# A change to a kernel

A Trainium2 kernel in Tile for eight cores. Each change is traced through the code before it is run; then its result is given, and at the end why.

## The inputs

From the reference program:

~~~python
D_MODEL = 1024
BATCH = 1
SEQ = 256
DEPTH = 2
N_HEADS = 16
HEAD_DIM = D_MODEL // N_HEADS
N_KV_GROUPS = 4
HEADS_PER_GROUP = N_HEADS // N_KV_GROUPS
N_BRANCH = 3
CMP_LEN = 32
CMP_STRIDE = 16
CMP_HIDDEN = 4 * HEAD_DIM
SLC_LEN = 64
SLC_TOP_N = 16
WINDOW = 512
Q_BLOCK = 64
D_FF = 2816
CONV_WIDTH = 3
RMS_EPS = 1e-6
NEG_INF = -1e30
FORCE_SCORE = 1e30
kernel_name = "yoco_shortconv_nsa_macaron_trunk"
_drawn_inputs = setup_float32
def setup_float32(seed: int = 0) -> dict:
    key = jax.random.key(0)
    ks = jax.random.split(key, 20)
    f32 = jnp.float32
    D = D_MODEL
    n_a = DEPTH // 2
    n_b = DEPTH - n_a
    kv_cols = N_BRANCH * 2 * N_KV_GROUPS * HEAD_DIM
    def dense(k, shape, fan_in):
        return jax.random.normal(k, shape, f32) * fan_in ** -0.5
    def small(k, shape, s):
        return jax.random.normal(k, shape, f32) * s
    return {
        "x": jax.random.normal(ks[0], (BATCH, SEQ, D), f32),
        "c": jax.random.normal(ks[1], (BATCH, D), f32),
        "ada_w": dense(ks[2], (DEPTH, D, 9 * D), D),
        "ada_b": small(ks[3], (DEPTH, 9 * D), 0.01),
        "norm_g": 1.0 + small(ks[4], (DEPTH, 3, 2, D), 0.05),
        "ffn_w_in": dense(ks[5], (DEPTH, 2, D, 2 * D_FF), D),
        "ffn_w_out": dense(ks[6], (DEPTH, 2, D_FF, D), D_FF),
        "a_w_in": dense(ks[7], (n_a, D, 3 * D), D),
        "a_conv": dense(ks[8], (n_a, CONV_WIDTH, D), CONV_WIDTH),
        "a_w_out": dense(ks[9], (n_a, D, D), D),
        "kv_norm_g": 1.0 + small(ks[10], (D,), 0.05),
        "kv_ada_w": dense(ks[11], (D, 2 * D), D),
        "kv_ada_b": small(ks[12], (2 * D,), 0.01),
        "kv_w": dense(ks[13], (D, kv_cols), D),
        "cmp_pos": small(ks[14], (2, CMP_LEN, HEAD_DIM), 0.1),
        "cmp_w1": dense(ks[15], (2, CMP_LEN * HEAD_DIM, CMP_HIDDEN), CMP_LEN * HEAD_DIM),
        "cmp_w2": dense(ks[16], (2, CMP_HIDDEN, HEAD_DIM), CMP_HIDDEN),
        "b_w_in": dense(ks[17], (n_b, D, N_HEADS * HEAD_DIM + N_BRANCH * N_HEADS), D),
        "b_w_out": dense(ks[18], (n_b, N_HEADS * HEAD_DIM, D), N_HEADS * HEAD_DIM),
    }
def setup_float32(seed=0):
    import zlib
    import numpy as np
    out = dict(_drawn_inputs(seed))
    spreads = {}
    factors = {'ada_b': 2.838, 'kv_norm_g': 3.079, 'kv_ada_b': 8.0, 'cmp_pos': 9.158}
    for name, (base, spread) in spreads.items():
        noise = np.random.default_rng([zlib.crc32(name.encode()), seed]).standard_normal(out[name].shape)
        drawn = base * np.exp(spread * noise) if base else spread * noise
        out[name] = jnp.asarray(drawn.astype(out[name].dtype))
    for name, factor in factors.items():
        out[name] = (out[name] * factor).astype(out[name].dtype)
    return out
def setup_inputs():
    return {k: jnp.asarray(v).astype(jnp.bfloat16) for k, v in setup_float32(0).items()}
~~~

## The kernel

This version passes the check below.

~~~python
import math
import concourse.bass as bass
from concourse import mybir
BF = mybir.dt.bfloat16
F32 = mybir.dt.float32
ALU = mybir.AluOpType
ACT = mybir.ActivationFunctionType
AX = mybir.AxisListType
GROUPS = [list(range(8))]
W8 = ("core_a", "core_b", "hbm")
D = 1024
NEG = -1e30
EPS = 1e-6
def input_shard_spec():
    return {
        "ffn_w_out": (None, None, W8, None),
        "a_w_out": (None, W8, None),
        "b_w_out": (None, W8, None),
        "a_conv": (None, None, W8),
        "kv_ada_w": (None, W8),
        "cmp_w1": ("hbm", None, None),
        "cmp_w2": ("hbm", None, None),
        "cmp_pos": ("hbm", None, None),
    }
class K:
    def __init__(self, tc, ins, outs):
        self.tc, self.nc = tc, tc.nc
        full = lambda v: v[tuple(slice(None) for _ in v.shape)]
        self.ins = {k: full(v) for k, v in ins.items()}
        self.out = full(outs[0])
    def t(self, shape, dt, name, pool=None):
        return (pool or self.cp).tile(shape, dt, name=name)
    def ps(self, tag, shape, dt=F32):
        return self.pp[tag].tile(shape, dt, name="ps_" + tag)
    def load(self, out, in_):
        return self.nc.sync.dma_start(out=out, in_=in_)
    def exchange(self, dst, src, pace=0, **pat):
        cc = self.cc
        sem = self.sems.pop(0)
        inc = cc.remote_dma_broadcast_einops(dst, src, remote_sem=sem, **pat)
        if pace and self.queue:
            self.pump(pace, self.nc.gpsimd.nop())
        cc.wait_inc(sem, inc, acquire=[dst])
    def buffers(self):
        self.yr = [[self.t([128, 1024], BF, f"y_rcv{a}{i}") for i in range(2)] for a in range(2)]
        self.hr = [[self.t([128, 8, 8, 16], BF, f"h_rcv{a}{i}") for i in range(2)] for a in range(2)]
        self.kr = [self.t([128, 8, 8, 16], BF, f"k_rcv{a}") for a in range(2)]
        self.mr = {(l, s): self.t([128, 8, 3], F32, f"m_rcv{l}{s}") for l in range(2) for s in range(3)}
        self.mkr = self.t([128, 8, 2], F32, "mk_rcv")
        self.cr = self.t([128, 8, 16], BF, "c_rcv")
        every = self.yr[0] + self.yr[1] + self.hr[0] + self.hr[1] + self.kr + list(self.mr.values()) + [self.mkr, self.cr]
        full = lambda v: v[tuple(slice(None) for _ in v.shape)]
        return [full(v) for v in every]
    def sigmoid(self, out, z, scale=1.0):
        nc = self.nc
        nc.vector.tensor_scalar_max(out, z, -40.0 / scale)
        nc.scalar.activation(out, out, ACT.Exp, scale=-scale)
        nc.scalar.activation(out, out, ACT.Ln, bias=1.0)
        return nc.scalar.activation(out, out, ACT.Exp, scale=-1.0)
    def rsqrt(self, y, ss):
        self.nc.scalar.activation(y, ss, ACT.Ln, scale=1.0 / D, bias=self.eps[:])
        self.nc.scalar.activation(y, y, ACT.Exp, scale=-0.5)
    def load_vecs(self):
        nc, ins = self.nc, self.ins
        v1 = self.t([128, 128], BF, "v1")
        v2 = self.t([128, 128], BF, "v2")
        v3 = self.t([128, 128], BF, "v3")
        rows = lambda ap, n: ap.rearrange(n + " (c q) -> (" + n + " c) q", q=128)
        v0 = self.t([8, 128], BF, "v0")
        self.load(v0[:], rows(ins["c"], "b"))
        self.v = (v0, v1, v2, v3)
    def load_vecs2(self):
        ins = self.ins
        v0, v1, v2, v3 = self.v
        rows = lambda ap, n: ap.rearrange(n + " (c q) -> (" + n + " c) q", q=128)
        self.load(v1[0:96, :], ins["norm_g"].rearrange("l s j (c q) -> (l s j c) q", q=128))
        self.load(v2[0:72, :], rows(ins["ada_b"][0:1], "b"))
    def load_late_vecs(self):
        ins, v3 = self.ins, self.v[3]
        rows = lambda ap, n: ap.rearrange(n + " (c q) -> (" + n + " c) q", q=128)
        for out, in_ in (
            (v3[0:72, :], rows(ins["ada_b"][1:2], "b")),
            (v3[72:80, :], ins["kv_norm_g"].rearrange("(c q) -> c q", q=128)),
            (v3[80:96, :], ins["kv_ada_b"].rearrange("(c q) -> c q", q=128)),
            (v3[96:99, :], ins["a_conv"][0]),
            (v3[99:115, :], ins["cmp_pos"].rearrange("k (j l) d -> (k j) (l d)", l=2)),
        ):
            self.load(out, in_)
    def consts(self):
        nc = self.nc
        ident = self.t([128, 128], BF, "ident")
        nc.gpsimd.memset(ident[:], 0.0)
        nc.gpsimd.affine_select(out=ident[:], in_=ident[:], compare_op=ALU.not_equal, fill=1.0, base=0, pattern=[[-1, 128]], channel_multiplier=1)
        self.ident = ident
        self.eps = self.t([128, 1], F32, "eps")
        nc.vector.memset(self.eps[:], EPS)
        self.ones = self.t([128, 128], BF, "ones")
        nc.vector.memset(self.ones[:], 1.0)
        selr = self.t([128, 16], F32, "selr")
        nc.vector.reduce_sum(selr[:], ident[:].rearrange("p (r j) -> p j r", j=16), axis=AX.X)
        self.identf = self.t([6, 6], F32, "identf")
        nc.vector.tensor_copy(self.identf[:], ident[0:6, 0:6])
        self.sel = self.t([128, 16], BF, "sel")
        nc.vector.tensor_copy(self.sel[:], selr[:])
    def late_consts(self):
        nc = self.nc
        mask = self.t([128, 128], BF, "mask")
        nc.gpsimd.memset(mask[:], 0.0)
        nc.gpsimd.affine_select(out=mask[:], in_=mask[:], compare_op=ALU.is_ge, fill=NEG, base=0, pattern=[[-1, 128]], channel_multiplier=1)
        self.mask = mask
        self.cmask = []
        for a in range(2):
            m = self.t([128, 16], BF, f"cmask{a}")
            nc.gpsimd.memset(m[:], 0.0)
            nc.gpsimd.affine_select(out=m[:], in_=m[:], compare_op=ALU.is_ge, fill=NEG, base=a * 128 - 31, pattern=[[-16, 16]], channel_multiplier=1)
            self.cmask.append(m)
        yield
        self.valid = self.t([128, 1], F32, "valid")
        nc.gpsimd.memset(self.valid[:], 1.0)
        nc.gpsimd.affine_select(out=self.valid[:], in_=self.valid[:], compare_op=ALU.is_ge, fill=0.0, base=-31, pattern=[[0, 1]], channel_multiplier=1)
        it = self.t([128, 544], F32, "iota")
        nc.gpsimd.iota(it[:, 0:256], pattern=[[1, 256]], base=0, channel_multiplier=0, allow_small_or_imprecise_dtypes=True)
        nc.gpsimd.iota(it[:, 256:512], pattern=[[1, 256]], base=0, channel_multiplier=0, allow_small_or_imprecise_dtypes=True)
        nc.gpsimd.iota(it[:, 512:528], pattern=[[16, 16]], base=31, channel_multiplier=0, allow_small_or_imprecise_dtypes=True)
        nc.gpsimd.iota(it[:, 528:544], pattern=[[1, 16]], base=1, channel_multiplier=0, allow_small_or_imprecise_dtypes=True)
        yield
        P = nc.gpsimd
        slope = self.t([128, 16], F32, "slope")
        nc.scalar.activation(slope[:], it[:, 528:544], ACT.Exp, scale=-0.5 * math.log(2.0))
        own = self.t([128, 2], F32, "slope_own")
        nc.vector.tensor_copy(own[:], slope[:, bass.ds(self.pid_v * 2, 2)])
        hi = self.t([128, 2], BF, "slope_hi")
        P.tensor_copy(hi[:], own[:])
        lo = self.t([128, 2], BF, "slope_lo")
        P.tensor_tensor(lo[:], own[:], hi[:], ALU.subtract)
        self.qa, self.ka = [], []
        for j in range(2):
            q = self.t([128, 256], BF, f"qa{j}")
            k = self.t([128, 528], BF, f"ka{j}")
            nc.gpsimd.memset(q[:], 0.0)
            nc.gpsimd.memset(k[:], 0.0)
            r = 64 if j == 0 else 0
            for off, s in ((0, hi), (32, lo)):
                P.tensor_copy(q[r + off:r + off + 1, :], s[r + off:r + off + 1, j:j + 1].to_broadcast([1, 256]))
                P.tensor_copy(k[r + off:r + off + 1, :], it[r + off:r + off + 1, 0:528])
            self.qa.append(q)
            self.ka.append(k)
            yield
    def q(self, us, out, in_):
        self.queue.append((us, out, in_, self.need))
    def pump(self, us, after=None):
        while self.queue and (us > 0 or self.queue[0][3] <= self.hb + 1):
            t, out, in_, _ = self.queue.pop(0)
            i = self.load(out, in_)
            if after is not None:
                self.tc.add_manual_dep(i.ins, after.ins.name, mybir.DependencyInfo(mybir.DependencyClass.Sync, mybir.DependencyReason.DATA), reason="load pacing")
            us -= t
    def load_ada(self, layer, sub):
        w = self.ap_.tile([128, 8, 384], BF, name="ada_w")
        src = self.ins["ada_w"][layer].rearrange("(k p) f -> p k f", p=128)
        for k in range(0, 8, 4):
            self.q(1.2, w[:, k:k + 4], src[:, k:k + 4, bass.ds(self.pid_s * 384 + sub * 3072, 384)])
        self.ada_w[layer, sub] = w
    def load_ffn(self, layer, i):
        nc, ins = self.nc, self.ins
        w = self.ap_.tile([128, 8, 2, 352], BF, name="win")
        src = ins["ffn_w_in"][layer, i].rearrange("(k p) f -> p k f", p=128)
        for g in range(2):
            for k in range(0, 8, 4):
                self.q(1.1, w[:, k:k + 4, g, :], src[:, k:k + 4, bass.ds(self.pid_s * 352 + g * 2816, 352)])
        wo = self.ap_.tile([128, 3, D], BF, name="wout")
        self.q(0.8, wo[:, 0, :], ins["ffn_w_out"][layer, i, 0:128])
        self.q(0.8, wo[:, 1, :], ins["ffn_w_out"][layer, i, 128:256])
        self.q(0.7, wo[0:96, 2, :], ins["ffn_w_out"][layer, i, 256:352])
        return w, wo
    def load_conv(self):
        ins = self.ins
        w = self.t([128, 8, 3, 128], BF, "wconv")
        src = ins["a_w_in"][0].rearrange("(k p) f -> p k f", p=128)
        for j in (1, 2, 0):
            for k in range(0, 8, 4):
                self.q(0.75, w[:, k:k + 4, j, :], src[:, k:k + 4, bass.ds(self.pid_s * 128 + j * 1024, 128)])
        wo = self.t([128, 1, D], BF, "wconvo")
        self.q(0.8, wo[:, 0, :], ins["a_w_out"][0])
        return w, wo
    def load_kv(self):
        ins = self.ins
        wa = self.t([128, 8, 256], BF, "kvada")
        for k in range(0, 8, 4):
            self.q(0.8, wa[:, k:k + 4], ins["kv_ada_w"].rearrange("(k p) f -> p k f", p=128)[:, k:k + 4])
        src = ins["kv_w"].rearrange("(k p) f -> p k f", p=128)
        g = (self.pid_s // 2) * 64
        wk = self.t([128, 8, 2, 64], BF, "wk")
        wv = self.t([128, 8, 2, 64], BF, "wv")
        wc = self.t([128, 8, 64], BF, "wc")
        self.kvq = []
        self.kvq.append((0.8, wc[:], src[:, :, bass.ds(g + (self.pid_s % 2) * 256, 64)]))
        for b in range(2):
            self.kvq.append((0.8, wk[:, :, b, :], src[:, :, bass.ds(g + (b + 1) * 512, 64)]))
            self.kvq.append((0.8, wv[:, :, b, :], src[:, :, bass.ds(g + (b + 1) * 512 + 256, 64)]))
        w1 = self.t([128, 16, 256], BF, "cmpw1")
        for j in range(0, 16, 4):
            self.kvq.append((0.8, w1[:, j:j + 4], ins["cmp_w1"][0].rearrange("(j p) h -> p j h", p=128)[:, j:j + 4]))
        w2 = self.t([128, 2, 64], BF, "cmpw2")
        self.kvq.append((0.2, w2[:], ins["cmp_w2"][0].rearrange("(j p) h -> p j h", p=128)))
        return wa, wk, wv, wc, w1, w2
    def load_nsa(self):
        ins = self.ins
        src = ins["b_w_in"][0].rearrange("(k p) f -> p k f", p=128)
        wq = self.t([128, 8, 128], BF, "wq")
        for k in range(0, 8, 4):
            self.q(0.75, wq[:, k:k + 4], src[:, k:k + 4, bass.ds(self.pid_s * 128, 128)])
        wga = self.t([128, 8, 48], BF, "wga")
        self.q(0.6, wga[:], src[:, :, 1024:1072])
        wo = self.t([128, 1, D], BF, "wnsao")
        self.q(0.8, wo[:, 0, :], ins["b_w_out"][0])
        return wq, wga, wo
    def start_late(self):
        self.vt3 = self.vec(3, 115)
    def matvec(self, w, n):
        p = self.ps("sm", [128, n])
        for i in range(n):
            for k in range(8):
                self.nc.tensor.matmul(p[:, i:i + 1], w[:, k, i * 128:(i + 1) * 128], self.sc[:, k:k + 1], start=(k == 0), stop=(k == 7))
        return p
    def mods(self, layer, sub, pace=0):
        nc = self.nc
        V = nc.vector
        kv = (layer, sub) == (1, 0)
        p = self.matvec(self.ada_w[layer, sub], 3)
        mine = self.t([128, 3], F32, f"modm{layer}{sub}")
        V.tensor_copy(mine[:], p[:])
        every = self.mr[layer, sub]
        self.exchange(every[:], mine[:], 0 if kv else pace, repeat="R p f -> S p R f")
        if kv:
            p = self.matvec(self.w_kv[0], 2)
            mine = self.t([128, 2], F32, "modmk")
            V.tensor_copy(mine[:], p[:])
            self.exchange(self.mkr[:], mine[:], pace, repeat="R p f -> S p R f")
        yield
        m = self.t([128, 24], F32, f"mod{layer}{sub}")
        bias = (self.vt2 if layer == 0 else self.vt3)[:, sub * 24:sub * 24 + 24]
        V.tensor_tensor(m[:], every[:].rearrange("p r f -> p (r f)"), bias, ALU.add)
        gi = ((layer * 3 + sub) * 2) * 8
        A = self.t([128, 8], F32, f"modA{layer}{sub}")
        V.scalar_tensor_tensor(A[:], m[:, 8:16], 1.0, self.vt1[:, gi:gi + 8], ALU.add, ALU.mult)
        gt = self.t([128, 8], F32, f"modG{layer}{sub}")
        V.scalar_tensor_tensor(gt[:], m[:, 16:24], 1.0 if sub == 1 else 0.5, self.vt1[:, gi + 8:gi + 16], ALU.mult, ALU.mult)
        self.M[layer, sub] = A, m[:, 0:8], gt
        if kv:
            m = self.t([128, 16], F32, "modk")
            V.tensor_tensor(m[:], self.mkr[:].rearrange("p r f -> p (r f)"), self.vt3[:, 80:96], ALU.add)
            A = self.t([128, 8], F32, "modAk")
            V.scalar_tensor_tensor(A[:], m[:, 8:16], 1.0, self.vt3[:, 72:80], ALU.add, ALU.mult)
            self.mkv = A, m[:, 0:8]
        yield
    def vec(self, i, n):
        p = self.ps("sm", [128, 128], BF)
        self.nc.tensor.transpose(p[:, 0:n], self.v[i][0:n, :], self.ident[0:n, 0:n])
        o = self.t([128, 128], F32, f"vt{i}")
        self.nc.vector.tensor_copy(o[:, 0:n], p[:, 0:n])
        return o
    def start_c(self):
        c = self.vec(0, 8)
        s = self.t([128, 8], F32, "cs")
        self.sigmoid(s[:], c[:, 0:8])
        self.sc = self.t([128, 8], BF, "sc")
        self.nc.vector.tensor_tensor(self.sc[:], s[:], c[:, 0:8], ALU.mult)
    def start_x(self):
        nc = self.nc
        xf = [self.t([128, D], BF, f"xf{a}") for a in range(2)]
        xo = self.t([32, D], BF, "xo")
        nc.scalar.dma_start(out=xf[0][:], in_=self.ins["x"][0, 0:128])
        self.xf, self.xo = xf, xo
    def start_norm(self, a):
        nc = self.nc
        xa = self.xf[a][:]
        sq = self.wp.tile([128, D], BF, name="x_fin")
        ss = self.t([128, 1], F32, f"x_ss{a}")
        nc.scalar.activation(sq[:], xa, ACT.Square, accum_out=ss[:])
        yield
        r = self.t([128, 1], F32, f"x_r{a}")
        self.rsqrt(r[:], ss[:])
        xn = self.wp.tile([128, D], BF, name="x_out")
        nc.vector.tensor_scalar_mul(xn[:], xa, r[:])
        p = self.ps(("b3", "y0")[a], [128, 8, 128], BF)
        for c in range(8):
            nc.tensor.transpose(p[:, c, :], xn[:, c * 128:(c + 1) * 128], self.ident[:])
        yield
        h = self.t([128, 8, 128], BF, f"xh{a}")
        nc.vector.tensor_copy(h[:, 0:4], p[:, 0:4])
        nc.vector.tensor_copy(h[:, 4:8], p[:, 4:8])
        self.xh.append(h)
        yield
    def start_own(self):
        nc = self.nc
        p = self.ps("sm", [128, 8, 32], BF)
        for c in range(8):
            nc.tensor.transpose(p[:, c, :], self.xo[:, c * 128:(c + 1) * 128], self.ident[0:32, 0:32])
        self.x = []
        for a in range(2):
            x = self.xp[a].tile([128, 8, 16], F32, name=f"x{a}")
            nc.vector.tensor_copy(x[:], p[:, :, 16 * a:16 * a + 16])
            self.x.append(x)
    def start_h(self, a, A, B):
        nc = self.nc
        h = self.hp.tile([128, 8, 128], BF, name="h0")
        self.h0[a] = lambda k: h[:, k, :]
        for c in (0, 2, 1, 4, 3, 6, 5, 7):
            if c % 2 and c < 7:
                nc.scalar.activation(h[:, c, :], self.xh[a][:, c, :], ACT.Identity, scale=A[:, c:c + 1], bias=B[:, c:c + 1])
            else:
                nc.vector.tensor_scalar(h[:, c, :], self.xh[a][:, c, :], A[:, c:c + 1], B[:, c:c + 1], ALU.mult, ALU.add)
    def front_ffn(self, a, h, w, res):
        nc = self.nc
        win = w[0]
        V, S = nc.vector, nc.scalar
        hid = self.wp.tile([128, 3, 128], BF, name="f_h")
        size = (128, 128, 96)
        e = [self.wp.tile([128, 128], F32, name=f"f_e{m}")[0:size[m]] for m in range(3)]
        g = [None] * 3
        gu = [self.wp.tile([128, 128], F32, name=f"f_g{m}")[0:size[m]] for m in range(3)]
        def mm(p, j, m):
            for k in range(8):
                nc.tensor.matmul(p, win[:, k, j, m * 128:m * 128 + size[m]], h(k), start=(k == 0), stop=(k == 7))
        def clamp(m):
            g[m] = self.ps(f"b{m}", [128, 128])[0:size[m]]
            mm(g[m], 0, m)
            V.tensor_scalar_max(gu[m], g[m], -40.0)
        def exp(m):
            S.activation(e[m], gu[m], ACT.Exp, scale=-1.0)
        def ln(m):
            S.activation(e[m], e[m], ACT.Ln, bias=1.0)
        def sig(m):
            S.activation(e[m], e[m], ACT.Exp, scale=-1.0)
        def up(m):
            u = self.ps(("b3", "y1", "b0")[m], [128, 128])[0:size[m]]
            mm(u, 1, m)
            return u
        def gate(m, u):
            V.tensor_tensor(gu[m], gu[m], u, ALU.mult)
        def mul(m):
            V.tensor_tensor(hid[0:size[m], m], e[m], gu[m], ALU.mult)
        clamp(0)
        exp(0)
        clamp(1)
        yield
        ln(0)
        exp(1)
        clamp(2)
        sig(0)
        yield
        ln(1)
        u0 = up(0)
        yield
        exp(2)
        sig(1)
        gate(0, u0)
        u1 = up(1)
        yield
        ln(2)
        mul(0)
        u2 = up(2)
        gate(1, u1)
        yield
        sig(2)
        mul(1)
        yield
        gate(2, u2)
        mul(2)
        yield
        res.extend([(hid[:, 0, :], 128), (hid[:, 1, :], 128), (hid[0:96, 2, :], 96)])
    def front_conv(self, a, h, w, res):
        nc = self.nc
        def mm(p, j):
            for k in range(8):
                nc.tensor.matmul(p, w[0][:, k, j, :], h(k), start=(k == 0), stop=(k == 7))
        if a == 0:
            self.cv = self.t([128, 258], F32, "conv_v")
            nc.vector.memset(self.cv[:, 0:2], 0.0)
        V = nc.vector
        pc = self.ps("b0", [128, 128])
        mm(pc[:], 1)
        cs = self.wp.tile([128, 128], F32, name="c_s")
        nc.scalar.copy(cs[:], pc[:])
        pu = self.ps("b1", [128, 128])
        mm(pu[:], 2)
        o = 128 * a
        v = self.cv
        V.tensor_tensor(v[:, o + 2:o + 130], cs[:], pu[:], ALU.mult)
        yield
        pb = self.ps("b2", [128, 128])
        mm(pb[:], 0)
        y = self.wp.tile([128, 128], F32, name="c_y")
        cw = self.vt3[:, 96:99]
        V.tensor_scalar_mul(y[:], v[:, o:o + 128], cw[:, 0:1])
        yield
        V.scalar_tensor_tensor(y[:], v[:, o + 1:o + 129], cw[:, 1:2], y[:], ALU.mult, ALU.add)
        yield
        V.scalar_tensor_tensor(y[:], v[:, o + 2:o + 130], cw[:, 2:3], y[:], ALU.mult, ALU.add)
        b = self.wp.tile([128, 128], BF, name="c_b")
        V.tensor_tensor(b[:], y[:], pb[:], ALU.mult)
        yield
        self.spin(2)
        res.append((b[:], 128))
    def kv_dup(self):
        nc = self.nc
        wa, wk, wv, wc, w1, w2 = self.w_kv
        self.vtok = self.t([128, 2, 2, 64], BF, "vtok")
        self.kvc = self.t([128, 256], BF, "kvc")
        self.wkd = self.t([128, 8, 2, 2, 64], BF, "wkd")
        self.wcd = self.t([128, 8, 2, 64], BF, "wcd")
        for j in range(2):
            nc.gpsimd.tensor_copy(self.wcd[:, :, j, :], wc[:])
            nc.gpsimd.tensor_copy(self.wkd[:, :, :, j, :], wk[:])
        self.pos = self.t([128, 16], BF, "posb")
        nc.gpsimd.tensor_copy(self.pos[:], self.vt3[:, 99:115])
    def kv_dup2(self):
        self.w2d = self.t([128, 2, 2, 64], BF, "w2d")
        for j in range(2):
            self.nc.gpsimd.tensor_copy(self.w2d[:, :, j, :], self.w_kv[5][:])
    def kv_src(self, a, h):
        nc = self.nc
        o = 128 * a
        pc = self.ps(f"b{a}", [128, 128])
        for k in range(8):
            nc.tensor.matmul(pc[:], self.wcd[:, k].rearrange("p j d -> p (j d)"), h(k), start=(k == 0), stop=(k == 7))
        nc.scalar.copy(self.kvc[0:64, o:o + 128], pc[0:64])
        if a == 0:
            nc.vector.tensor_copy(self.kvc[64:128, 0:127], pc[64:128, 1:128])
        else:
            nc.vector.tensor_copy(self.kvc[64:128, 127:255], pc[64:128])
    def kv_proj(self, a, h):
        nc = self.nc
        wv = self.w_kv[2]
        o = 128 * a
        pk = self.ps("y0" if a == 0 else "b3", [128, 2, 128])
        for b in range(2):
            for k in range(8):
                nc.tensor.matmul(pk[:, b, :], self.wkd[:, k, b].rearrange("p j d -> p (j d)"), h(k), start=(k == 0), stop=(k == 7))
        yield
        pv = self.ps("y1" if a == 0 else "b2", [128, 128])
        for k in range(8):
            nc.tensor.matmul(pv[:], wv[:, k].rearrange("p b d -> p (b d)"), h(k), start=(k == 0), stop=(k == 7))
        yield
        for j in range(2):
            s = slice(64 * j, 64 * j + 64)
            dst = self.ka[j][s, 0:512].rearrange("p (b t) -> p b t", b=2)[:, :, o:o + 128]
            if j == 0:
                nc.vector.tensor_copy(dst, pk[s])
            else:
                nc.scalar.copy(dst, pk[s])
        vT = self.wp.tile([128, 128], BF, name="v_T")
        nc.vector.tensor_copy(vT[:], pv[:])
        yield
        pt = self.ps("sm", [128, 128], BF)
        nc.tensor.transpose(pt[:], vT[:], self.ident[:])
        nc.scalar.copy(self.vtok[:, a].rearrange("p b d -> p (b d)"), pt[:])
        yield
    def kv_cmp(self):
        nc = self.nc
        wa, wk, wv, wc, w1, w2 = self.w_kv
        w2d, pos = self.w2d, self.pos
        pb = self.ps("sm", [128, 2])
        for m in range(2):
            for j in range(16):
                nc.tensor.matmul(pb[:, m:m + 1], w1[:, j, m * 128:(m + 1) * 128], pos[:, j:j + 1], start=(j == 0), stop=(j == 15))
        bias = self.t([128, 2], F32, "cmpb")
        nc.vector.tensor_copy(bias[:], pb[:])
        yield
        ph = self.ps("sm", [128, 2, 16])
        for m in range(2):
            for j in range(16):
                nc.tensor.matmul(ph[:, m, 0:15], w1[:, j, m * 128:(m + 1) * 128], self.kvc[:, 2 * j:2 * j + 225:16], start=(j == 0), stop=(j == 15))
        x = self.t([128, 2, 16], F32, "cmp_x")
        nc.vector.memset(x[:], 0.0)
        for m in range(2):
            nc.vector.tensor_scalar_add(x[:, m, 0:15], ph[:, m, 0:15], bias[:, m:m + 1])
        yield
        x2 = self.t([128, 2, 16], F32, "cmp_x2")
        nc.vector.tensor_tensor(x2[:], x[:], x[:], ALU.mult)
        nc.vector.tensor_scalar(x2[:], x2[:], 0.044715, 1.0, ALU.mult, ALU.add)
        nc.vector.tensor_tensor(x2[:], x2[:], x[:], ALU.mult)
        s = self.t([128, 2, 16], F32, "cmp_s")
        self.sigmoid(s[:], x2[:], scale=2.0 * math.sqrt(2.0 / math.pi))
        yield
        hid = self.t([128, 2, 16], BF, "cmp_h")
        nc.vector.tensor_tensor(hid[:], s[:], x[:], ALU.mult)
        po = self.ps("sm", [128, 16])
        for m in range(2):
            nc.tensor.matmul(po[:], w2d[:, m].rearrange("p j d -> p (j d)"), hid[:, m, :], start=(m == 0), stop=(m == 1))
        mine = self.t([128, 16], BF, "cmp_mine")
        nc.vector.memset(mine[:], 0.0)
        nc.vector.tensor_copy(mine[:, 0:15], po[:, 0:15])
        self.exchange(self.cr[:], mine[:], repeat="R p f -> S p R f")
        yield
    def kv_steps(self, h):
        proj = [self.kv_proj(b, h[b]) for b in range(2)]
        cmp = self.kv_cmp()
        for b in range(2):
            self.kv_src(b, h[b])
        next(cmp)
        yield
        for g in (cmp, proj[0], proj[0], proj[1], proj[1], cmp, proj[0], cmp, proj[1], proj[0], proj[1]):
            next(g)
            yield
    def cmp_out(self):
        nc = self.nc
        every = self.cr
        two = self.t([128, 2, 16], BF, "cmp_two")
        nc.vector.tensor_copy(two[:], every[:, bass.ds((self.pid_v // 2) * 2, 2), :])
        for j in range(2):
            s = slice(64 * j, 64 * j + 64)
            nc.vector.tensor_copy(self.ka[j][s, 512:528], two[s, 0, :])
        pv = self.ps("sm", [16, 64], BF)
        nc.tensor.transpose(pv[:], two[0:64, 1, :], self.ident[0:64, 0:64])
        self.vcmp = self.t([16, 64], BF, "vcmp")
        nc.vector.tensor_copy(self.vcmp[:], pv[:])
    def front_nsa(self, a, h, w, res):
        nc = self.nc
        wq, wga, wo = w
        o = 128 * a
        n = a + 1
        nk = 128 * n
        V, S = nc.vector, nc.scalar
        pq = self.ps("b2" if a == 0 else "y0", [128, 128])
        for k in range(8):
            nc.tensor.matmul(pq[:], wq[:, k, :], h(k), start=(k == 0), stop=(k == 7))
        if a == 1:
            yield
        V.tensor_scalar_mul(self.qa[0][0:64, o:o + 128], pq[0:64, :], 0.125)
        S.activation(self.qa[1][64:128, o:o + 128], pq[64:128, :], ACT.Copy, scale=0.125)
        if a == 0:
            yield
        nm = self.wp.tile([128, 3, 2], F32, name="n_m")
        sm = self.wp.tile([128, 3, 2], F32, name="n_s")
        p = self.wp.tile([128, 2, 528], BF, name="n_p")
        sc = [None, None]
        def score(j):
            sc[j] = self.ps(f"b{j}", [128, 2, 256])
            for b in range(2):
                nc.tensor.matmul(sc[j][:, b, 0:nk], self.qa[j][:, o:o + 128], self.ka[j][:, 256 * b:256 * b + nk], start=True, stop=False)
                nc.tensor.matmul(sc[j][:, b, o:o + 128], self.ident[:], self.mask[:], start=False, stop=True)
            V.reduce_max(nm[:, 1:3, j], sc[j][:, :, 0:nk], axis=AX.X, negate=True)
        def exp1(j, b):
            S.activation(p[:, j, 256 * b:256 * b + nk], sc[j][:, b, 0:nk], ACT.Exp, bias=nm[:, 1 + b, j:j + 1], accum_out=sm[:, 1 + b, j:j + 1])
        pT = [self.wp.tile([128, 5, 128], BF, name=f"n_pT{j}") for j in range(2)]
        def turn(j):
            pt = self.ps(f"b{2 + j}", [128, 4, 128], BF)
            for b in range(2):
                for i in range(n):
                    nc.tensor.transpose(pt[:, b * n + i, :], p[:, j, 256 * b + 128 * i:256 * b + 128 * i + 128], self.ident[:])
            if j == 0:
                V.tensor_copy(pT[j][:, 0:2 * n], pt[:, 0:2 * n])
            else:
                S.copy(pT[j][:, 0:2 * n], pt[:, 0:2 * n])
        pc = [None]
        def score_cmp():
            pc[0] = self.ps("y1" if a == 0 else "sm", [128, 2, 16])
            for j in range(2):
                nc.tensor.matmul(pc[0][:, j, :], self.qa[j][:, o:o + 128], self.ka[j][:, 512:528], start=True, stop=False)
                nc.tensor.matmul(pc[0][:, j, :], self.ident[:], self.cmask[a][:], start=False, stop=True)
            V.reduce_max(nm[:, 0, :], pc[0][:], axis=AX.X, negate=True)
        def exps_cmp():
            for j in range(2):
                S.activation(p[:, j, 512:528], pc[0][:, j, :], ACT.Exp, bias=nm[:, 0, j:j + 1], accum_out=sm[:, 0, j:j + 1])
        score(0)
        score(1)
        if a == 0:
            exp1(0, 0)
            exp1(0, 1)
        yield
        if a == 1:
            exp1(0, 0)
            exp1(0, 1)
            score_cmp()
        else:
            self.wg = self.t([128, 8, 3, 2], BF, "wg")
            V.tensor_copy(self.wg[:], wga[:].rearrange("p k (b i) -> p k b i", b=3)[:, :, :, bass.ds(self.pid_v * 2, 2)])
        pg = self.ps("y0" if a == 0 else "y1", [6, 128])
        for k in range(8):
            nc.tensor.matmul(pg[:], self.wg[:, k].rearrange("p b j -> p (b j)"), h(k), start=(k == 0), stop=(k == 7))
        sgT = self.wp.tile([6, 128], F32, name="n_sg")
        V.tensor_scalar_max(sgT[:], pg[:], -40.0)
        exp1(1, 0)
        if a == 1:
            exps_cmp()
        yield
        exp1(1, 1)
        S.activation(sgT[:], sgT[:], ACT.Exp, scale=-1.0)
        S.activation(sgT[:], sgT[:], ACT.Ln, bias=1.0)
        S.activation(sgT[:], sgT[:], ACT.Exp, scale=-1.0)
        if a == 0:
            self.cmp_out()
            score_cmp()
        turn(0)
        yield
        if a == 0:
            exps_cmp()
        turn(1)
        yield
        sg = self.ps("sm", [128, 6])
        nc.tensor.transpose(sg[:], sgT[:], self.identf[:])
        yield
        ptc = self.ps("b2", [16, 2, 128], BF)
        for j in range(2):
            nc.tensor.transpose(ptc[:, j, :], p[:, j, 512:528], self.ident[:])
        for j in range(2):
            S.copy(pT[j][0:16, 4], ptc[:, j, :])
        wt = self.wp.tile([128, 3, 2], F32, name="n_w")
        V.tensor_scalar_max(sm[:], sm[:], 1e-30)
        V.reciprocal(sm[:], sm[:])
        V.tensor_tensor(wt[:].rearrange("p b j -> p (b j)"), sm[:].rearrange("p b j -> p (b j)"), sg[:], ALU.mult)
        if a == 0:
            V.tensor_scalar_mul(wt[:, 0, :], wt[:, 0, :], self.valid[:])
        po = self.ps("b3", [128, 3, 2, 64])
        for j in range(2):
            for b in range(2):
                for i in range(n):
                    nc.tensor.matmul(po[:, 1 + b, j, :], pT[j][:, b * n + i, :], self.vtok[:, i, b, :], start=(i == 0), stop=(i == n - 1))
            nc.tensor.matmul(po[:, 0, j, :], pT[j][0:16, 4, :], self.vcmp[:], start=True, stop=True)
        ob = self.wp.tile([128, 3, 2, 64], BF, name="n_ob")
        V.tensor_tensor(ob[:].rearrange("p b j d -> p (b j) d"), po[:].rearrange("p b j d -> p (b j) d"),
                        wt[:].rearrange("p b j -> p (b j)").unsqueeze(2).to_broadcast([128, 6, 64]), ALU.mult)
        yield
        oP = self.ps("sm", [128, 128])
        for b in range(3):
            nc.tensor.matmul(oP[:], ob[:, b].rearrange("p j d -> p (j d)"), self.ident[:], start=(b == 0), stop=(b == 2))
        oT = self.wp.tile([128, 128], BF, name="n_oT")
        S.copy(oT[:], oP[:])
        yield
        res.append((oT[:], 128))
    def send_y(self, a, hid, wo, pace):
        nc = self.nc
        snd = self.sp.tile([128, 2, 512], BF, name="y_snd")
        n = len(hid)
        y = [self.ps(f"y{f}", [128, 512]) for f in range(2)]
        for i in range(n):
            hh, kk = hid[i]
            for f in range(2):
                nc.tensor.matmul(y[f][:], hh, wo[0:kk, i, f * 512:(f + 1) * 512], start=(i == 0), stop=(i == n - 1))
        nc.vector.tensor_copy(snd[:, 0, :], y[0][:])
        nc.scalar.copy(snd[:, 1, :], y[1][:])
        yield
        rcv = self.yr[a][0]
        self.yr[a].reverse()
        self.exchange(rcv[:], snd[:].rearrange("p a b -> p (a b)"), pace, rearrange="R (S t) f -> S (R t) f")
        self.rcv[a] = rcv
    def reduce(self, a):
        r = self.ps("sm", [128, 8, 16])
        for c in range(8):
            self.nc.tensor.matmul(r[:, c, :], self.rcv[a][:, c * 128:(c + 1) * 128], self.sel[:], start=True, stop=True)
        return r
    def sumsq(self, sq):
        ss = self.ps("sm", [128, 16])
        for c in range(8):
            self.nc.tensor.matmul(ss[:], self.ones[:], sq[:, c, :], start=(c == 0), stop=(c == 7))
        r = self.wp.tile([128, 16], F32, name="r_r")
        return ss, r
    def rln(self, ss, r):
        self.nc.scalar.activation(r[:], ss[:], ACT.Ln, scale=1.0 / D, bias=self.eps[:])
    def rexp(self, r):
        self.nc.scalar.activation(r[:], r[:], ACT.Exp, scale=-0.5)
        return r[:].unsqueeze(1).to_broadcast([128, 8, 16])
    def colb(self, v):
        return v.unsqueeze(2).to_broadcast([128, 8, 16])
    def residual(self, a, gate, last):
        nc = self.nc
        r = self.reduce(a)
        sq = self.wp.tile([128, 8, 16], BF, name="y_sq")
        nc.scalar.activation(sq[:], r[:], ACT.Square)
        yg = self.wp.tile([128, 8, 16], F32, name="y_g")
        nc.vector.tensor_tensor(yg[:], r[:], self.colb(gate[:]), ALU.mult)
        yield
        ss, r = self.sumsq(sq)
        self.rln(ss, r)
        yield
        nc.vector.tensor_tensor(yg[:], yg[:], self.rexp(r), ALU.mult)
        yield
        if last:
            x = self.sp.tile([128, 8, 16], BF, name="h_snd")
        else:
            x = self.xp[a].tile([128, 8, 16], F32, name=f"x{a}")
        nc.vector.tensor_tensor(x[:], yg[:], self.x[a][:], ALU.add)
        self.x[a] = x
        yield
    def send_h(self, a, nxt, res):
        nc = self.nc
        mods = self.M[nxt]
        mkv = self.mkv if nxt == (1, 0) else None
        x = self.x[a]
        sq = self.wp.tile([128, 8, 16], BF, name="h_sq")
        nc.scalar.activation(sq[:], x[:], ACT.Square)
        xa = self.wp.tile([128, 8, 16], F32, name="h_xa")
        nc.vector.tensor_tensor(xa[:], x[:], self.colb(mods[0][:]), ALU.mult)
        yield
        ss, r = self.sumsq(sq)
        yield
        self.rln(ss, r)
        stats = self.rexp(r)
        res.append(self.send_mod(self.next_h(a), xa, stats, mods[1], self.hb == 8))
        if mkv:
            xk = self.wp.tile([128, 8, 16], F32, name="h_xk")
            nc.vector.tensor_tensor(xk[:], x[:], self.colb(mkv[0][:]), ALU.mult)
            res.append(self.send_mod(self.kr[a], xk, stats, mkv[1], False))
    def next_h(self, a):
        self.hr[a].reverse()
        return self.hr[a][0]
    def send_mod(self, every, xa, stats, B, paced):
        nc = self.nc
        nc.vector.tensor_tensor(xa[:], xa[:], stats, ALU.mult)
        h = self.sp.tile([128, 8, 16], BF, name="h_snd")
        nc.vector.tensor_tensor(h[:], xa[:], self.colb(B), ALU.add)
        self.exchange(every[:].rearrange("p r c t -> p r (c t)"), h[:].rearrange("p c t -> p (c t)"), paced * self.budget, repeat="R p f -> S p R f")
        return lambda k: every[:, :, k, :]
    def finish(self, a):
        nc = self.nc
        xb = self.x[a]
        every = self.next_h(a)
        self.exchange(every[:].rearrange("p r c t -> p r (c t)"), xb[:].rearrange("p c t -> p (c t)"), repeat="R p f -> S p R f")
        yield
        o = self.wp.tile([128, 8, 128], BF, name="x_out")
        xr = self.wp.tile([128, 8, 128], BF, name="x_fin")
        for i in range(2):
            src = every[:, :, 4 * i:4 * i + 4, :].rearrange("p r c t -> p c r t")
            dst = xr[:, 4 * i:4 * i + 4, :].rearrange("p c (r t) -> p c r t", r=8)
            if i == 0:
                nc.vector.tensor_copy(dst, src)
            else:
                nc.scalar.copy(dst, src)
        for i in range(2):
            p = self.ps(f"b{2 * a + i}", [128, 4, 128], BF)
            for c in range(4):
                nc.tensor.transpose(p[:, c, :], xr[:, 4 * i + c, :], self.ident[:])
            if i == 0:
                nc.vector.tensor_copy(o[:, 0:4], p[:])
            else:
                nc.scalar.copy(o[:, 4:8], p[:])
        nc.sync.dma_start(out=self.out[0, a * 128:(a + 1) * 128, :], in_=o[:].rearrange("p c q -> p (c q)"))
    def front(self, i, a, h):
        l, s, kind, w = self.stages[i]
        hid = []
        yield from kind(a, h, w, hid)
        yield from self.send_y(a, hid, w[-1], self.budget if a == 1 or i + 1 == len(self.stages) else 0)
    def chain(self, i, a, res):
        l, s = self.stages[i][:2]
        nxt = self.stages[i + 1][:2] if i + 1 < len(self.stages) else None
        yield from self.residual(a, self.M[l, s][2], not nxt)
        if nxt:
            yield from self.send_h(a, nxt, res)
        else:
            yield from self.finish(a)
    def spin(self, n):
        p = self.ps("sm", [128, 512])
        for i in range(n):
            self.nc.tensor.matmul(p[:].rearrange("p (a b) -> p a b", a=4), self.ones[:], self.ident[:].unsqueeze(1).to_broadcast([128, 4, 128]), start=True, stop=True)
    def weave(self, pattern, keep=None, **gens):
        for c in pattern:
            next(keep if c == "G" else gens[c], None)
        for g in gens.values():
            for _ in g:
                pass
    def run(self):
        nc, tc = self.nc, self.tc
        self.pid_s = nc.sync.partition_id()
        self.pid_v = nc.vector.partition_id()
        self.queue, self.ada_w, self.rcv, self.M = [], {}, [None, None], {}
        self.mkv = None
        self.budget = 4.8
        nc.scalar.preload_act_table_set("natural_log_exp_and_others")
        self.start_x()
        self.load_vecs()
        self.need, self.hb = 0, -9
        self.load_ada(0, 0)
        for _ in range(2):
            self.pump(0.01)
        self.load(self.xf[1][:], self.ins["x"][0, 128:256])
        self.load_vecs2()
        w00 = self.load_ffn(0, 0)
        self.pump(0.01)
        self.load_late_vecs()
        for a in range(2):
            self.q(0.1, self.xo[16 * a:16 * a + 16, :], self.ins["x"][0, bass.ds(self.pid_s * 16 + a * 128, 16), :])
        self.need = 0
        self.load_ada(0, 1)
        self.need = 2
        wc = self.load_conv()
        self.load_ada(0, 2)
        self.need = 4
        w01 = self.load_ffn(0, 1)
        self.load_ada(1, 0)
        self.need = 6
        self.w_kv = self.load_kv()
        w10 = self.load_ffn(1, 0)
        self.load_ada(1, 1)
        self.queue += [(*v, 7) for v in self.kvq]
        self.need = 8
        wn = self.load_nsa()
        self.load_ada(1, 2)
        self.need = 9
        w11 = self.load_ffn(1, 1)
        self.consts()
        self.stages = [
            (0, 0, self.front_ffn, w00),
            (0, 1, self.front_conv, wc),
            (0, 2, self.front_ffn, w01),
            (1, 0, self.front_ffn, w10),
            (1, 1, self.front_nsa, wn),
            (1, 2, self.front_ffn, w11),
        ]
        E = mybir.EngineType
        with tc.manual_schedule(engines={E.PE, E.Pool, E.SP, E.DVE, E.Activation}):
            shared = self.buffers()
            with tc.collective(replica_groups=GROUPS, shared_outs=shared, sems=34) as cc:
                self.cc, self.sems = cc, list(cc.sems)
                self.main()
    def main(self):
        self.xh, self.h0 = [], [None, None]
        norm = [self.start_norm(a) for a in range(2)]
        next(norm[0])
        self.start_c()
        next(norm[0])
        next(norm[0])
        mod = self.mods(0, 0, 8.0)
        next(norm[1])
        next(mod)
        self.vt1 = self.vec(1, 96)
        self.vt2 = self.vec(2, 72)
        next(norm[1])
        self.spin(2)
        next(mod)
        self.start_h(0, *self.M[0, 0][0:2])
        h = self.h0
        def begin():
            next(norm[1])
            yield
            self.start_h(1, *self.M[0, 0][0:2])
            yield
            self.start_own()
        hkv = [None, None]
        n = len(self.stages)
        late = self.late_consts()
        next(late)
        done = iter(())
        prev, mod = None, done
        for i in range(n):
            for a in range(2):
                res = []
                self.hb = 2 * i + a
                f = self.front(i, a, h[a])
                if self.hb == 7:
                    self.kv_dup()
                pat = "CFCFFCFFCMFCFCCFF" if self.hb == 4 else "FCFCFCFCMFCFCFCF"
                if i == 1:
                    pat = "FCFCFCCFMCCCFF" if a == 0 else "CCFCFCFMCFCCFF"
                if (i, a) == (n - 1, 1):
                    pat = "FCFCFCFCCFFFFF"
                if i == 0 and a == 0:
                    pat = "FFFFFCFFCFC"
                if self.hb == 8:
                    pat = "KKFCKCKKKCKCMCKKKCCFFFKFGFFGFFKF"
                    g = self.front(i, 1, lambda k, r=res: r[0](k))
                if self.hb == 9:
                    f = g
                    pat = "FCFCFCCMCFCCFFFF"
                c = self.chain(*prev, res) if prev else begin()
                self.weave(pat, F=f, C=c, M=mod, K=kv if self.hb == 8 else done, keep=g if self.hb == 8 else None)
                if res:
                    h[prev[1]] = res[0]
                    if len(res) > 1:
                        hkv[prev[1]] = res[1]
                if (i, a) == (0, 1):
                    self.start_late()
                    next(late)
                if a == 1 and i in (0, 1, 2):
                    next(late, None)
                    if i == 2:
                        self.weave("", L=late)
                prev, mod = (i, a), done
                if a == 0 and i + 1 < n:
                    mod = self.mods(*self.stages[i + 1][:2], self.budget)
                    next(mod)
                if self.hb == 7:
                    kv = self.kv_steps(hkv)
                    self.kv_dup2()
        self.weave("", C=self.chain(*prev, []))
def kernel(tc, ins, outs):
    k = K(tc, ins, outs)
    PS = bass.MemoryType.PSUM
    with tc.tile_pool(name="cp", bufs=1) as cp, tc.tile_pool(name="ap", bufs=2) as ap_, tc.tile_pool(name="wp", bufs=2) as wp, \
            tc.tile_pool(name="sp", bufs=3) as sp, tc.tile_pool(name="hp", bufs=2) as hp, \
            tc.tile_pool(name="xp0", bufs=2) as xp0, tc.tile_pool(name="xp1", bufs=2) as xp1, \
            tc.tile_pool(name="ps_b", bufs=1, space=PS) as pb, tc.tile_pool(name="ps_s", bufs=2, space=PS) as psm:
        k.cp, k.ap_, k.wp, k.sp, k.hp, k.xp = cp, ap_, wp, sp, hp, (xp0, xp1)
        k.pp = {"b0": pb, "b1": pb, "b2": pb, "b3": pb, "y0": pb, "y1": pb, "sm": psm}
        k.run()
~~~

## The check

Each version is built for the chip and then run in the instruction-level simulator with its race detector on. The run must end, and the outputs must be finite and agree with the reference within bounds. A version can fail by a data race, a semaphore race, a deadlock, NaN or inf, wrong values, a read of memory that it has not written, or a refusal by the build. The simulator fills memory that was never written with NaN and refuses most reads of bytes that still belong to an earlier tile. Tile gives a tile its slot at its first write; tiles of one tag take their slots in the order in which the code first writes them, while other ready work may be reordered; a deadlock over slots is found when the kernel is built.

## Change 1, to the kernel above

~~~diff
--- before.py
+++ after.py
@@ -564,6 +564,10 @@
         def exps_cmp():
             for j in range(2):
                 S.activation(p[:, j, 512:528], pc[0][:, j, :], ACT.Exp, bias=nm[:, 0, j:j + 1], accum_out=sm[:, 0, j:j + 1])
+        def gates():
+            S.activation(sgT[:], sgT[:], ACT.Exp, scale=-1.0)
+            S.activation(sgT[:], sgT[:], ACT.Ln, bias=1.0)
+            S.activation(sgT[:], sgT[:], ACT.Exp, scale=-1.0)
         score(0)
         score(1)
         if a == 0:
@@ -587,10 +591,8 @@
             exps_cmp()
         yield
         exp1(1, 1)
-        S.activation(sgT[:], sgT[:], ACT.Exp, scale=-1.0)
-        S.activation(sgT[:], sgT[:], ACT.Ln, bias=1.0)
-        S.activation(sgT[:], sgT[:], ACT.Exp, scale=-1.0)
         if a == 0:
+            gates()
             self.cmp_out()
             score_cmp()
         turn(0)
@@ -598,6 +600,8 @@
         if a == 0:
             exps_cmp()
         turn(1)
+        if a == 1:
+            gates()
         yield
         sg = self.ps("sm", [128, 6])
         nc.tensor.transpose(sg[:], sgT[:], self.identf[:])
@@ -858,11 +862,11 @@
                 if i == 0 and a == 0:
                     pat = "FFFFFCFFCFC"
                 if self.hb == 8:
-                    pat = "KKFCKCKKKCKCMCKKKCCFFFKFGFFGFFKF"
+                    pat = "KKFCKCKKKCKCMCKKKCCFFFKFGFFFFGKF"
                     g = self.front(i, 1, lambda k, r=res: r[0](k))
                 if self.hb == 9:
                     f = g
-                    pat = "FCFCFCCMCFCCFFFF"
+                    pat = "FCFCCFCMCFCCFFFF"
                 c = self.chain(*prev, res) if prev else begin()
                 self.weave(pat, F=f, C=c, M=mod, K=kv if self.hb == 8 else done, keep=g if self.hb == 8 else None)
                 if res:
~~~

### Trace

1. The hunks in order.
   - Hunk 1 adds a local `gates()`: three in-place ScalarE activations on `sgT` (tag `n_sg`, [6,128] F32).
   - Hunk 2 removes those lines from after `exp1(1, 1)` and calls `gates()` there only for a == 0.
   - Hunk 3 calls `gates()` after `turn(1)` for a == 1.
   - Hunk 4 changes the hb == 8 pattern tail from `GFFGFFKF` to `GFFFFGKF`, which moves the second step of the kept front (i=4, a=1) behind two more F steps. It concerns tags `y0`, `y1`, `b0`, `b1`, `n_*`.
   - Hunk 5 changes the hb == 9 pattern from `FCFCFCCM...` to `FCFCCFCM...`: the third C step goes ahead of the third F step. It concerns `sm`, `r_r`, `y_g`.

2. Hunk 1. Is `sgT` bound when `gates()` runs? The closure reads it at call time; `sgT = self.wp.tile([6, 128], F32, name="n_sg")` is executed in the third segment, and both calls come later. The operands are SBUF F32 on ScalarE, which is legal, and Exp and Ln both belong to the preloaded `natural_log_exp_and_others` set. Closed.

3. Hunk 2, a == 0. The order stays `exp1(1,1)`, Exp, Ln, Exp, `cmp_out`, `score_cmp`, `turn(0)`, so that block's instruction order is unchanged.

4. Hunk 3, a == 1. Does `nc.tensor.transpose(sg[:], sgT[:], self.identf[:])` still read the finished sigmoid? The transpose is in the segment after `turn(1)`, following the yield, so all three activations are issued before it and Tile adds the cross-engine wait. `V.tensor_scalar_max(sgT[:], pg[:], -40.0)` is two segments earlier than `gates()`. In the segments between, no other front allocates `n_sg`. Closed.

5. Hunk 4 needs step numbers. For a == 0, `front_nsa` yields after: (1) the q scaling, (2) scores and exp1(0,·), (3) `pg` and exp1(1,0), (4) `turn(0)`, (5) `turn(1)`, (6) `sg`, (7) `ob`, (8) `oT`. Then `send_y` yields at (9) after its matmuls and the two copies; step 10 does the exchange.
   For a == 1 the first yield is directly after the `pq` matmuls (`if a == 1: yield`). Its second step scales `pq` into `qa`, runs `score(0)` and `score(1)`, and yields.

6. Counting the new string `KKFCKCKKKCKCMCKKKCCFFFKFGFFFFGKF`: F1 is the third letter, F2 to F4 are the `FFF`, then K, F5, G1, F6 F7 F8 F9, G2, K, F10. The old string had G1 after F5, then F6 F7, G2, F8 F9, K, F10. Thus G2 now follows F9, where `send_y` for a == 0 sits.
   The seven C letters still finish `residual` (4 yields) and `send_h` (2 yields plus the end) before G1, so `r[0]` exists. K keeps its twelve steps, K12 coming last.

7. Which PSUM tiles cross the gap between G1 and G2? G1 executes `pq = self.ps("b2" if a == 0 else "y0", [128, 128])` with a == 1, so it writes tag `y0`, held in pool `ps_b` with bufs=1: one slot. The readers of this `pq` are `V.tensor_scalar_mul(self.qa[0][0:64, o:o + 128], pq[0:64, :], 0.125)` and `S.activation(self.qa[1][64:128, o:o + 128], pq[64:128, :], ACT.Copy, scale=0.125)`. Both are in G2.
   G1's own turn in the slot is clean: the earlier `y0` users, `kv_proj` a=0 and `pg` of F3, have been read by then.

8. What else takes `y0` between G1 and G2? F6 uses `sm`, F7 uses `b2` and `b3`, F8 uses `sm`. F9 runs `y = [self.ps(f"y{f}", [128, 512]) for f in range(2)]` followed by matmuls into `y[0]` and `y[1]`. In the old string, G2 had read `pq` before F9, so the slot came free. In the new string, F9's first write of `y[0]` comes while `pq` still has two unissued readers.

9. Can the `y[0]` matmul proceed anyway? A tile's release depends on all its accessors, so the slot of `pq` goes free only when G2's VectorE and ScalarE reads are done. The PE instruction must wait for both.

10. Can these reads run first? Code order on VectorE is: F9 `nc.vector.tensor_copy(snd[:, 0, :], y[0][:])`, then G2's `V.tensor_scalar_mul(... pq ...)`. On ScalarE it is: F9 `nc.scalar.copy(snd[:, 1, :], y[1][:])`, then G2's activation of `pq`.
    The VectorE copy needs `y[0]`, whose matmul needs the slot, which needs the VectorE scaling behind the copy. ScalarE closes a second cycle: its copy needs `y[1]`, whose matmuls alternate with those of `y[0]` on PE (`for f in range(2)`) and sit behind the blocked first one. The Trainium skill (PSUM) states that the ScalarE and VectorE queues are strict FIFO, so neither engine overtakes.

11. Could the scheduler place G2's ready reads ahead? `run` wraps everything in `tc.manual_schedule(engines={E.PE, E.Pool, E.SP, E.DVE, E.Activation})`, which names PE, DVE and Activation; the weave strings are the means of setting order. Its implementation is not printed. By its name and arguments those engines keep code order, so nothing lifts the scaling above the copy. If reordering were allowed the cycle would open, which is the one remaining doubt.

12. Hunk 5. Does the moved C3 disturb `sm`? C3 is `nc.vector.tensor_tensor(yg[:], yg[:], self.rexp(r), ALU.mult)`: ScalarE Exp on `r_r` and one VectorE multiply, with no PSUM. F5 is `turn(1)` into `b3` plus the gates, with no `sm`. At F6 `sg` takes one `sm` slot, C6's `ss` takes the other, C7 reads `ss`, F7 reads `sg`: two slots, two tiles. Closed.

13. Other tags under hunk 4. G2 takes `b0` and `b1`, last read by a == 0's exponentials in F2 to F4, which are issued before it. The a == 1 tiles of `n_m`, `n_s`, `n_p` take the second of two slots. `ka` columns for keys 128 to 255 are written by K10, ahead of F2. These stay sound.

14. Weighing. The gate move and the hb == 9 shift close. The moved G2 leaves `pq` holding the single `y0` slot while F9 requests it, with the releasing reads behind F9's copies on both VectorE and ScalarE. The cycle depends on fixed code order rather than timing, and a slot deadlock is found when the kernel is built. No data is compared before that point. The forecast is a deadlock over slot `y0`.

Verdict before the run: it deadlocks (chance of passing: 5 in 100).

### Result

The version deadlocked.

~~~text
concourse.bass_interp.DeadlockException: Deadlock detected!
Tile ps_y0_1979 (needed by I-1981, InstMatmult from kernel.py::645) is waiting for a slot of tag 'ps_y0' (without tag= or offset=, a tile's tag is its name) of pool 'ps_b' (bufs=1); all of that tag's slots are held by ps_y0_1942.
If the tiles on a line above must be live at the same time, raise bufs= for their tag or give some of them another tag.
Core 0, ins I-1982, InstMatmult from kernel.py::645 deadlocked waiting for instruction I-1981, InstMatmult from kernel.py::645 to start in instruction I-1982
Core 0, ins I-1983, InstTensorCopy from kernel.py::646 deadlocked waiting for instruction I-1981, InstMatmult from kernel.py::645 to complete in instruction I-1983
Core 0, ins I-1984, InstTensorCopy from kernel.py::647 deadlocked waiting for instruction I-1982, InstMatmult from kernel.py::645 to complete in instruction I-1984
Core 0, ins I-1985, InstTensorScalarPtr from kernel.py::531 deadlocked waiting for instruction I-1983, InstTensorCopy from kernel.py::646 to start in instruction I-1985
Core 0, ins I-1986, InstActivation from kernel.py::532 deadlocked waiting for instruction I-1985, InstTensorScalarPtr from kernel.py::531 to complete in instruction I-1986
Core 0, ins I-1986, InstActivation from kernel.py::532 deadlocked waiting for instruction I-1984, InstTensorCopy from kernel.py::647 to start in instruction I-1986
Core 0, ins I-1993, InstMatmult from kernel.py::542 deadlocked waiting for instruction I-1985, InstTensorScalarPtr from kernel.py::531 to complete in instruction I-1993
Core 0, ins I-1993, InstMatmult from kernel.py::542 deadlocked waiting for instruction I-1982, InstMatmult from kernel.py::645 to start in instruction I-1993
Core 0, ins I-1994, InstMatmult from kernel.py::543 deadlocked waiting for instruction I-1993, InstMatmult from kernel.py::542 to start in instruction I-1994
Core 0, ins I-1995, InstMatmult from kernel.py::542 deadlocked waiting for
~~~

## Trying a fix

Steps 7 to 10 found it: `ps_y0_1942` is G1's `pq`, `ps_y0_1979` F9's `y[0]`. I-1981 wants the slot; I-1985 and I-1986 read `pq` behind copies I-1983 and I-1984. G2 must precede F9; placing it after F8 keeps one step of the delay.

~~~diff
--- before.py
+++ after.py
@@ -863,5 +863,5 @@
                     pat = "FFFFFCFFCFC"
                 if self.hb == 8:
-                    pat = "KKFCKCKKKCKCMCKKKCCFFFKFGFFFFGKF"
+                    pat = "KKFCKCKKKCKCMCKKKCCFFFKFGFFFGFKF"
                     g = self.front(i, 1, lambda k, r=res: r[0](k))
                 if self.hb == 9:
~~~

The tail becomes G1, F6, F7, F8, G2, F9, K, F10, so both readers of `pq` are issued before `y[0]` asks for slot `y0`. Against the passing order only F8 and G2 trade places: F8 uses `sm` and `n_oT`, while G2 uses `b0`, `b1`, `qa` and `n_m`. Letter counts stay the same. The gate move and the hb == 9 shift run for the first time; at most two `sm` tiles are live there, so the remaining risk is small. Chance of passing: 94 in 100.

The patched version passed the check.

The run confirms that the whole change, with G2 between F8 and F9, builds and agrees with the reference in the simulator; it was not run on a chip. The patch cures the slot cycle and adds no dependency. It gives up one of the two steps by which the change delayed G2. The gate move and the hb == 9 string passed together with it; no run tested either alone.

## Why change 1 failed

Rule, from the pool code and the message: a new tile needs a free slot, and under `tc.manual_schedule` these engines start in code order. A release cannot come first when its reader is coded, on the same engine, behind an instruction that waits, directly or through other instructions, for the new tile. The passing kernel's `GFFGFFKF` kept the scalings of `pq` ahead of the matmuls of `send_y`.

On a chip. The build stops while the instructions are being ordered, so no program exists and nothing reaches a chip.

The trace in hindsight. Steps 7 to 10 decided it and hold. One clause is false: step 11 says that `run` wraps everything in `tc.manual_schedule`, while `start_x`, the first loads and `consts` come before that `with`. The fronts are issued from `main`, inside it, so the forecast does not change.

Step 11's doubt about `manual_schedule` is settled by the message, in which the scaling on VectorE waits for the copy "to start"; the ScalarE pair confirms step 10's second cycle. The message adds an edge that the trace lacks: the activation also waits for the VectorE scaling to complete, likely because both read `pq`.

The patched version keeps the gate move and the hb == 9 string and passes, which agrees with steps 2 to 4 and 12.

To carry over. When a weave string moves a generator step under a manual schedule, list the tiles held across its yield and, for each tag whose slots they fill, check that no remaining access to a held tile whose slot the next tile of that tag needs is coded, on its own engine or through a chain of waits, behind an instruction that waits for that next tile.
